# A change to a kernel

A Trainium2 kernel in Tile for eight cores. Each change is traced through the code before it is run; then its result is given, and at the end why.

## The inputs

From the reference program:

~~~python
D_MODEL = 1024
BATCH = 1
SEQ = 256
DEPTH = 2
HEAD_DIM = 64
ATTN_Q_HEADS = 8
ATTN_KV_HEADS = 2
ATTN_GROUP = ATTN_Q_HEADS // ATTN_KV_HEADS
ATTN_WIDTH = ATTN_Q_HEADS * HEAD_DIM
ATTN_KV_WIDTH = ATTN_KV_HEADS * HEAD_DIM
WINDOW = 128
ATTN_BLOCK = 128
RWKV_HEADS = 8
RWKV_WIDTH = RWKV_HEADS * HEAD_DIM
DECAY_LORA = 64
ICLR_LORA = 64
GATE_LORA = 128
RWKV_SIZES = (RWKV_WIDTH, RWKV_WIDTH, RWKV_WIDTH, DECAY_LORA, ICLR_LORA, GATE_LORA)
RWKV_COLS = sum(RWKV_SIZES)
RWKV_LN_EPS = 64e-5
RET_HEADS = 8
RET_WIDTH = RET_HEADS * HEAD_DIM
RET_CHUNK = 128
ROPE_BASE = 10000.0
N_BRANCH = 3
IN_SIZES = (ATTN_WIDTH, ATTN_KV_WIDTH, ATTN_KV_WIDTH, RWKV_COLS,
            RET_WIDTH, RET_WIDTH, RET_WIDTH, RET_WIDTH, N_BRANCH * D_MODEL)
IN_WIDTH = sum(IN_SIZES)
D_FF = -((-8 * D_MODEL) // (3 * 256)) * 256
NORM_EPS = 1e-6
kernel_name = 'hybrid_swa_rwkv7_retention_block'
~~~

The reference program's inputs, by name, type and shape, before any split over the cores:

~~~text
x: bfloat16 [1, 256, 1024]
norm1_g: bfloat16 [2, 1024]
w_in: bfloat16 [2, 1024, 7680]
attn_q_norm_g: bfloat16 [2, 64]
attn_k_norm_g: bfloat16 [2, 64]
attn_sinks: bfloat16 [2, 8]
w_attn_o: bfloat16 [2, 512, 1024]
rwkv_shift_mu: bfloat16 [2, 1792]
rwkv_w0: bfloat16 [2, 512]
rwkv_w2: bfloat16 [2, 64, 512]
rwkv_a0: bfloat16 [2, 512]
rwkv_a2: bfloat16 [2, 64, 512]
rwkv_g2: bfloat16 [2, 128, 512]
rwkv_k_k: bfloat16 [2, 512]
rwkv_k_a: bfloat16 [2, 512]
rwkv_r_k: bfloat16 [2, 8, 64]
rwkv_lnx_g: bfloat16 [2, 512]
rwkv_lnx_b: bfloat16 [2, 512]
w_rwkv_o: bfloat16 [2, 512, 1024]
w_ret_o: bfloat16 [2, 512, 1024]
w_out: bfloat16 [2, 1024, 1024]
norm2_g: bfloat16 [2, 1024]
w_ffn_gate: bfloat16 [2, 1024, 2816]
w_ffn_up: bfloat16 [2, 1024, 2816]
w_ffn_down: bfloat16 [2, 2816, 1024]
~~~

## The kernel

This version passes the check below. Parts that the changes do not touch are left out, as marked.

~~~python
import numpy as np
import ml_dtypes
import concourse.bass as bass
from concourse import mybir
A = mybir.ActivationFunctionType
OP = mybir.AluOpType
AX = mybir.AxisListType
BF = mybir.dt.bfloat16
F32 = mybir.dt.float32
ALL8 = ("core_a", "core_b", "hbm")
GROUPS = [list(range(8))]
L = 2
# ... lines 13 to 23 left out
def _consts():
    i = np.arange(128)
    c = {}
    c["ident"] = np.eye(128)
# ... lines 28 to 32 left out
    for b in (1, 4, 16):
        same = (j[:, None] // (4 * b)) == (j[None, :] // (4 * b))
        lev.append((same & (j[:, None] // b < j[None, :] // b)).astype(np.float64))
    c["lev"] = np.tile(np.concatenate(lev, 1), (2, 1))
    c["idc"] = np.tile(np.eye(64), (2, 2))
# ... lines 38 to 41 left out
    names = ["ident", "mar", "lev", "idc", "nid", "amask"]
# ... lines 43 to 59 left out
def kernel(tc, ins, outs):
    nc = tc.nc
    PE, V, S, G = nc.tensor, nc.vector, nc.scalar, nc.gpsimd
# ... lines 63 to 72 left out
    with es:
# ... lines 74 to 76 left out
        pools = {t: es.enter_context(tc.psum_pool(name=f"p{t}", bufs=b)) for t, b in (("R", 4), ("N", 2), ("B", 2))}
        cnt = [0]
        def sb(shape, dt=BF, tag=None, bufs=None):
            cnt[0] += 1
            kw = {}
            if tag is not None:
                kw["tag"] = tag
            if bufs is not None:
                kw["bufs"] = bufs
            return ap.tile(shape, dt, name=f"t{cnt[0]}", **kw)
        def ps(tag, shape, dt=F32):
            cnt[0] += 1
            return pools[tag].tile(list(shape), dt, name=f"p{tag}{cnt[0]}", tag=tag)
        def mm(o, l, r, start=True, stop=True):
            PE.matmul(o, l, r, start=start, stop=stop)
# ... lines 92 to 104 left out
        ident = idt[:]
        wrm = cp.tile([128, 1], F32, name="wrm")
        V.memset(wrm[:], 0.0)
        S.activation(wrm[:], wrm[:], A.Tanh)
# ... lines 109 to 117 left out
        for r, nme in ((10, "rwkv_w0"), (12, "rwkv_a0"), (14, "rwkv_k_k"), (16, "rwkv_k_a")):
            dmag(out=vrow[r:r + 2, 0:64], in_=ins[nme][:, :])
# ... lines 120 to 124 left out
        for r, nme in ((5, "attn_q_norm_g"), (7, "attn_k_norm_g")):
            dmag(out=vrow2[r:r + 2, 0:64], in_=ins[nme][:, :])
        dmag(out=vrow2[4:5, :], in_=ins["norm1_g"][1:2, bass.ds(pidg * 128, 128)])
        W = []
        def load_front(l, d):
# ... lines 130 to 138 left out
            for nme, k in (("w2", "rwkv_w2"), ("a2", "rwkv_a2")):
                t = d[nme] = wp.tile([128, 64], BF, name=f"{nme}{l}")
                q(out=t[0:64, :], in_=ins[k][l])
                q(out=t[64:128, :], in_=ins[k][l])
        def load_win(l, d):
# ... lines 144 to 150 left out
            d["g2"] = wp.tile([128, 64], BF, name=f"g2{l}")
            dma(out=d["g2"][:], in_=ins["rwkv_g2"][l])
# ... lines 153 to 155 left out
        def load_rest(l, d, after=None):
            def hold(t):
                if after is not None:
                    G.tensor_copy(t[0:1, 0, 0:1], after[0:1, 2:3])
            for b, n in (("wao", "w_attn_o"), ("wto", "w_ret_o"), ("wro", "w_rwkv_o")):
                t = d[b] = wp.tile([128, 8, 128], BF, name=f"{b}{l}")
                src = ins[n][l].rearrange("(h p) c -> p h c", p=64)
                hold(t)
                dma(out=t[0:64], in_=src)
                if n != "w_rwkv_o":
                    dma(out=t[64:128], in_=src)
# ... lines 167 to 182 left out
        for o, nme in ((0, "rwkv_lnx_g"), (64, "rwkv_lnx_b")):
            dma(out=brow[:, :, o:o + 64], in_=ins[nme][:, :].unsqueeze(0))
# ... lines 185 to 205 left out
        pt = ps("N", [128, 8], BF)
        PE.transpose(pt[:], grow[:], ident[0:8, 0:8])
# ... lines 208 to 216 left out
        for k in range(8):
            p = ps("RRRRNNBB"[k], (128, 256), BF)
            for n in range(2):
                PE.transpose(p[:, n * 128:(n + 1) * 128], xn[:, n, k * 128:(k + 1) * 128], ident)
            if k in (2, 4, 6):
                V.tensor_scalar_mul(xTp[0][:, k, 16:272], p[:], gcol[:, k:k + 1])
            else:
                S.activation(xTp[0][:, k, 16:272], p[:], A.Copy, scale=gcol[:, k:k + 1])
            xps.append(p)
        for k in range(8):
            V.scalar_tensor_tensor(xlo[:, k, :], xps[k][:], gcol[:, k:k + 1], xTp[0][:, k, 16:272], OP.mult, OP.subtract)
        for n in range(2):
            S.activation(junk[:], xn[:, n, :], A.Square, accum_out=ss0[:, n:n + 1], scale=1.0 / 32)
        vec = cp.tile([128, 24], F32, name="vec")
        vec2 = cp.tile([128, 9], F32, name="vec2")
# ... lines 232 to 240 left out
        def vec_consts():
            V.tensor_copy(vrow[0:20, 64:128], vrow[0:20, 0:64])
            pt = ps("N", [128, 20], BF)
            PE.transpose(pt[:], vrow[0:20, :], ident[0:20, 0:20])
# ... lines 245 to 247 left out
            V.tensor_scalar(oh[:], vec[:, 16:18], -0.5, 1.0, OP.mult, OP.add)
# ... lines 249 to 254 left out
        def late_consts():
            for l in range(L):
                V.tensor_scalar_mul(rkb[:, l, :], half2[:], vec[:, 18 + l:19 + l])
            pt = ps("N", [128, 9], BF)
            PE.transpose(pt[:], vrow2[:], ident[0:9, 0:9])
            S.copy(vec2[:], pt[:])
            G.tensor_tensor(ggc[:], vec2[:, 5:7], vec2[:, 7:9], OP.mult)
            G.tensor_scalar_mul(ggc[:], ggc[:], 0.125)
            for l in range(L):
                pb_ = ps("N", [128, 129])
                mm(pb_[:], onesb[0:1, :], brow[0:1, l, :])
                t = cp.tile([128, 129], F32, name=f"bb{l}")
                S.copy(t[:], pb_[:])
                bb.append(t)
        xres = cp.tile([128, 256], F32, name="xres0")
        def late_x():
            p = ps("B", (128, 256), BF)
            for n in range(2):
                PE.transpose(p[:, n * 128:(n + 1) * 128], xs_n[:, n, :], ident)
            S.copy(xres[:], p[:])
        def root(ss, eps, w):
            r = sb([128, w], F32, tag=f"rs{w}", bufs=4)
            root_to(r[:], ss, eps)
            return r
# ... lines 279 to 289 stand in the diff
            root_to(r3[:, 1:3], t, 1e-6)
            return r3
        def rows(tag, r3):
            p = ps(tag, [128, 129])
            for n in range(2):
                hn = slice(64 * n, 64 * n + 64)
                mm(p[hn, 1:129], r3[:, 1 + n:2 + n].to_broadcast([128, 64]), identf)
                mm(p[hn, 0:1], r3[:, n:n + 1].to_broadcast([128, 64]), identf[:, 127:128])
            return p
        def rows_all(tag, r3):
            p = ps(tag, [128, 257])
            mm(p[:, 0:1], r3[:, 0:1].to_broadcast([128, 128]), identf[:, 0:1])
            for n in range(2):
                mm(p[:, 1 + 128 * n:129 + 128 * n], r3[:, 1 + n:2 + n].to_broadcast([128, 128]), identf)
            rb = sb([128, 257], F32, tag="rb", bufs=2)
            S.copy(rb[:], p[:])
            return rb
        def rstd_parts(st, r):
            t = sb([128, 1], F32, tag="ssum", bufs=2)
            V.tensor_reduce(t[:], st.rearrange("p r n -> p n r"), axis=AX.X, op=OP.add)
            root_to(r, t[:], 1e-6)
        rstd = rstd_x(ss0[:])
        XO = 16
        PE_ONLY = {mybir.EngineType.PE}
        PE_DVE = {mybir.EngineType.PE, mybir.EngineType.DVE}
        for l in range(L):
            d = W[l]
            xp = xTp[l]
            last = l + 1 == L
            vN = sb([128, 2, 64], BF, tag="vN")
            yo = sb([128, 2, 64], BF, tag="yo")
# ... lines 321 to 329 stand in the diff
                for j, c0 in cols:
                    for k in range(8):
# ... lines 332 to 337 stand in the diff
                proj_c(pA, d["wl"], ((0, 0), (1, 64)))
                if l == 0:
                    proj_c(pB, d["wrkv"], ((0, 64),))
                    vec_consts()
                rb2 = rows("R", rstd)
                proj_c(pB, d["wrkv"], ((1, 0), (2, 128)) if l == 0 else ((0, 64), (1, 0), (2, 128)))
                rbs = sb([128, 129], F32, tag="rb2")
                S.copy(rbs[:], rb2[:])
                hs = []
                def mix(p, j, mrow, dt, nme):
                    h, dd = hs[p]
                    z = sb([128, 128], dt, tag=f"z{nme}")
                    V.scalar_tensor_tensor(z[:], dd[:, j, :], vc(mrow + l), h[:, j, 1:129], OP.mult, OP.add)
                    return z
                hA = sb([128, 2, 129], F32, tag="hA")
                dA = sb([128, 2, 128], F32, tag="dA")
                for j in range(2):
                    V.tensor_tensor(hA[:, j, :], pA[:, j, :], rbs[:], OP.mult)
                for j in range(2):
                    V.tensor_tensor(dA[:, j, :], hA[:, j, 0:128], hA[:, j, 1:129], OP.subtract)
                hs.append((hA, dA))
                zw = mix(0, 0, 0, F32, "w")
                tw = sb([128, 128], BF, tag="tw")
                S.activation(tw[:], zw[:], A.Tanh)
# ... lines 362 to 366 left out
                for a, b in ((0, 1), (1, 3)):
                    V.tensor_tensor(dB[:, a:b, :], hB[:, a:b, 0:128], hB[:, a:b, 1:129], OP.subtract)
                hs.append((hB, dB))
                yield 6 if l == 0 else 0
                if l == 0:
                    late_consts()
                pW = ps("R", (128, 2, 128))
# ... lines 374 to 379 left out
                if l == 0:
                    warm("R", 8)
                th = sb([128, 128], F32, tag="thw")
                S.activation(th[:], pW[:, 0, :], A.Tanh, bias=hf[:, 10 + l:11 + l], scale=0.5)
                ta = sb([128, 128], F32, tag="ta")
                S.activation(ta[:], pW[:, 1, :], A.Tanh, bias=hf[:, 12 + l:13 + l], scale=0.5)
                Q = sb([128, 129], F32, tag="Q")
                G.memset(Q[:, 0:1], 0.0)
                V.tensor_tensor_scan(Q[:, 1:129], onesf[:, 0:128], th[:], 0.0, op0=OP.add, op1=OP.add)
# ... lines 389 to 392 left out
                S.activation(Ee[:], Q[:], A.Exp, bias=qb[:, 0:1], scale=-0.5 * DEC)
                S.activation(Ff[:], Q[:], A.Exp, bias=qb[:, 1:2], scale=0.5 * DEC)
                zk = mix(1, 0, 6, F32, "k")
                kn = sb([128, 128], F32, tag="kn")
                S.activation(kn[:], zk[:], A.Copy, scale=ngk[:, l:l + 1])
                sqk = sb([128, 128], BF, tag="sqk")
                S.activation(sqk[:], kn[:], A.Square)
                zr = mix(1, 1, 4, F32, "r")
                u = sb([128, 128], F32, tag="u")
                V.tensor_scalar(u[:], ta[:], hf[:, 16 + l:17 + l], oh[:, l:l + 1], OP.mult, OP.add)
                kna = sb([128, 128], F32, tag="kna")
                V.scalar_tensor_tensor(kna[:], ta[:], 1.0, kn[:], OP.add, OP.mult)
                ar = sb([128, 2, 128], BF, tag="ar")
                bt = sb([128, 128], BF, tag="bt")
                kt = sb([128, 128], BF, tag="kt")
                V.tensor_tensor(ar[:, 0, :], kn[:], Ee[:, 0:128], OP.mult)
                V.scalar_tensor_tensor(bt[:], kna[:], 0.5, Ff[:, 1:129], OP.mult, OP.mult)
                V.tensor_tensor(ar[:, 1, :], zr[:], Ee[:, 1:129], OP.mult)
                kp = sb([128, 128], F32, tag="kp")
                V.tensor_tensor(kp[:], zk[:], u[:], OP.mult)
                V.tensor_tensor(kt[:], kp[:], Ff[:, 1:129], OP.mult)
                zv = mix(1, 2, 8, BF, "v")
                rkk = sb([128, 128], BF, tag="rkk")
                G.tensor_tensor(rkk[:], zr[:], kp[:], OP.mult)
# ... lines 417 to 423 stand in the diff
                nn = sb([128, 2], F32, tag="nn")
                mm(pn[:, 0:2], sqk[:], half2[:])
                V.tensor_scalar(nn[:], pn[:, 0:2], 1e-24, -1.0, OP.max, OP.mult)
                V.reciprocal(nn[:], nn[:])
                mk = cc("mar").rearrange("p (a t) -> p a t", a=2)
                lv = cc("lev").rearrange("p (b t) -> p b t", b=3)
                NL = sb([128, 2, 3, 64], BF, tag="NL")
                pc = [ps("R", (128, 64)) for n in range(2)]
                for hh in range(2):
                    q = slice(64 * hh, 64 * hh + 64)
                    for n in range(2):
                        hn = slice(64 * n, 64 * n + 64)
                        mm(pc[n][q, :], bt[hn, q], ar[hn, 0, q])
                for n in range(2):
                    V.scalar_tensor_tensor(NL[:, n, 0, :], pc[n][:], nn[:, n:n + 1], lv[:, 0, :], OP.mult, OP.mult)
                for n in range(2):
                    V.scalar_tensor_tensor(NL[:, n, 1:3, :], pc[n][:].unsqueeze(1).to_broadcast([128, 2, 64]),
                                           nn[:, n:n + 1], lv[:, 1:3, :], OP.mult, OP.mult)
                idc = cc("idc").rearrange("p (n t) -> p n t", n=2)
                nid = cc("nid")
                BL = [(n, slice(64 * hh, 64 * hh + 64)) for n in range(2) for hh in range(2)]
                kbN = sb([128, 2, 64], BF, tag="kbN")
                Mk = sb([128, 2, 2, 128], BF, tag="Mk")
                Mb = sb([128, 2, 128], BF, tag="Mb")
                N1 = sb([64, 2, 64], BF, tag="N1")
                def scores(p, src, n, a):
                    hn = slice(64 * n, 64 * n + 64)
                    mm(p[0:64], src[hn, 0:64], ar[hn, a, :])
                    mm(p[64:128, :, 64:128], src[hn, 64:128], ar[hn, a, 64:128])
                    mm(p[64:128, :, 0:64], zer[hn, 0:64], ar[hn, a, 0:64])
                def within(n):
                    hn = slice(64 * n, 64 * n + 64)
                    p = ps("R", (128, 2, 128))
                    scores(p[:, 1:2], bt, n, slice(1, 2))
                    mm(p[0:64, 0, 0:64], bt[hn, 0:64], ar[hn, 0, 64:128])
                    V.scalar_tensor_tensor(Mb[:, n], p[:, 1, :], nn[:, n:n + 1], mk[:, 1, :], OP.mult, OP.mult)
                    V.tensor_scalar_mul(N1[:, n], p[0:64, 0, 0:64], nn[0:64, n:n + 1])
                def keys(n):
                    p = ps("R", (128, 2, 128))
                    scores(p, kt, n, slice(0, 2))
                    V.tensor_tensor(Mk[:, n], p[:], mk, OP.mult)
                def small():
                    pv = ps("R", [128, 2, 128], BF)
                    PE.transpose(pv[:, 0, :], zv[:], ident)
                    PE.transpose(pv[:, 1, 0:64], kt[0:64, :], ident[0:64, 0:64])
                    PE.transpose(pv[:, 1, 64:128], bt[0:64, :], ident[0:64, 0:64])
                    S.copy(vN[:].rearrange("p n f -> p (n f)"), pv[:, 0, :])
                    S.copy(kbN[:, 0, :], pv[:, 1, 0:64])
                    S.activation(kbN[:, 1, :], pv[:, 1, 64:128], A.Copy, scale=nn[:, 0:1])
                def bonus():
                    pn = ps("R", [128, 4])
                    mm(pn[:, 2:4], rkk[:], rkb[:, l, :])
# ... lines 476 to 509 stand in the diff
                            mm(p[q, n, :], PT[q, n, :], Wc[q, n, :])
                        Ac = cmp("iA")
                        S.copy(Ac[:], p[:])
# ... lines 513 to 523 stand in the diff
                    V.tensor_copy(Wc[:], p[:])
                    if b < 2:
                        keys(b)
                    if b == 1:
                        bonus()
                Wf = sb([128, 2, 128], BF, tag="Wf")
                G.memset(Wf[64:128, :, 0:64], 0.0)
                for hh in range(2):
# ... lines 532 to 584 stand in the diff
            vv = sb([128, 2, 128], BF, tag="vv")
            srg = sb([128, 2, 64], F32, tag="srg")
# ... lines 587 to 617 stand in the diff
                    pn_ = ps("B", (128, 448))
# ... lines 619 to 629 stand in the diff
                    S.activation(h[:, 128:448], pn_[:, 128:448], A.Copy, scale=rs)
                    G.tensor_copy(vv[:, n, :], h[:, 256:384])
                    ssq = sb([128, 2], F32, tag="ssq", bufs=2)
                    jk = sb([128, 64], F32, tag="jk", bufs=2)
                    S.activation(jk[:], h[:, 0:64], A.Square, accum_out=ssq[:, 0:1], scale=0.125)
                    S.activation(jk[:], h[:, 64:128], A.Square, accum_out=ssq[:, 1:2], scale=0.125)
                    rq = root(ssq[:], 1e-6, 2)
                    qk = sb([128, 2, 64], F32, tag="qk", bufs=2)
                    G.tensor_tensor(qk[:], h[:, 0:128].rearrange("p (a c) -> p a c", a=2),
                                    rq[:].unsqueeze(2).to_broadcast([128, 2, 64]), OP.mult)
                    hr = h[:, 128:256].rearrange("p (a c) -> p a c", a=2)
                    cs_n = cs[:, n * 128:(n + 1) * 128]
                    t1 = sb([128, 2, 64], F32, tag="rt1", bufs=2)
                    t2 = sb([128, 2, 64], F32, tag="rt2", bufs=2)
                    rk2 = sb([128, 2, 64], BF, tag="rk2", bufs=2)
                    G.tensor_tensor(t1[:], hr, cs_n[:, 0:64].unsqueeze(1).to_broadcast([128, 2, 64]), OP.mult)
                    G.tensor_tensor(t2[:, :, 0:32], hr[:, :, 32:64],
                                    cs_n[:, 64:96].unsqueeze(1).to_broadcast([128, 2, 32]), OP.mult)
                    G.tensor_tensor(t2[:, :, 32:64], hr[:, :, 0:32],
                                    cs_n[:, 96:128].unsqueeze(1).to_broadcast([128, 2, 32]), OP.mult)
                    G.tensor_tensor(rk2[:], t1[:], t2[:], OP.add)
                    tr = sb([128, 64], F32, tag="tr", bufs=2)
                    S.activation(tr[:], h[:, 384:448], A.Tanh, scale=0.5)
                    V.scalar_tensor_tensor(srg[:, n, :], tr[:], 1.0, h[:, 384:448], OP.add, OP.mult)
                    qks.append((qk, rk2))
                def tposes(n):
                    qk, rk2 = qks[n]
                    tk = slice(n * 128, (n + 1) * 128)
# ... lines 658 to 761 stand in the diff
            mgt = sb([128, 2, 8, 128], BF, tag="rxA")
            mg = [mgt[:, n] for n in range(2)]
            x1gt = sb([128, 2, 8, 128], BF, tag="x1g")
            x1g = [x1gt[:, n] for n in range(2)]
            s1 = [sb([128, 8, 1], F32, tag=f"s1{n}") for n in range(2)]
            prt = [sb([128, 8, 128], BF, tag=f"prt{n}") for n in range(2)]
            if last:
                xd = [sb([128, 8, 128], BF, tag=f"fin{n}") for n in range(2)]
                s2 = []
            else:
                xd = [xTp[1][:, :, XO + n * 128:XO + n * 128 + 128] for n in range(2)]
                s2 = [sb([128, 8, 1], F32, tag=f"s2{n}") for n in range(2)]
            dsts = [rva[:], rvt[:]] + [t[:] for t in rvr] + mg + x1g + [t[:] for t in s1 + prt + s2] + [t if not last else t[:] for t in xd]
            ag = dict(repeat="R p f -> S p R f")
            with tc.collective(replica_groups=GROUPS, shared_outs=dsts, sems=len(dsts)) as c:
                nsem = [0]
                def send(dst, src, pat=ag):
                    sem = c.sems[nsem[0]]
                    nsem[0] += 1
                    inc = c.remote_dma_broadcast_einops(dst, src, remote_sem=sem, **pat)
                    c.wait_inc(sem, inc, acquire=[dst])
# ... lines 783 to 802 stand in the diff
                        mm(p, d["wro"][0:64, h, :], rvr[n][:, h, :], h == 0, h == 7)
# ... lines 804 to 822 stand in the diff
                        pass
                    for bi, (rv, wn_, j) in enumerate(((rva, "wao", 0), (rvt, "wto", 2))):
                        for n in range(2):
                            p = ps("BN"[n], (128, 128))
                            for h in range(8):
                                mm(p[:], d[wn_][64 * n:64 * n + 64, h, :], rv[64 * n:64 * n + 64, h, :], h == 0, h == 7)
                            V.scalar_tensor_tensor(acc[bi][:, TK[n]], tgs[j][:, TK[n]], 1.0, p[:], OP.add, OP.mult)
                    for n in range(2):
                        V.tensor_tensor(acc[0][:, TK[n]], acc[0][:, TK[n]], acc[1][:, TK[n]], OP.add)
                def send_x(xf, gcol_, dst, sdst):
                    xg = sb([128, 128], BF, tag="xg", bufs=2)
                    V.tensor_scalar_mul(xg[:], xf, vec2[:, gcol_:gcol_ + 1])
                    sq = sb([128, 128], BF, tag="sqx", bufs=2)
                    S.activation(sq[:], xf, A.Square)
                    p = ps("R", [128, 1])
                    mm(p[:], sq[:], mean1[:])
                    st = sb([128, 1], F32, tag="stx", bufs=2)
                    V.tensor_copy(st[:], p[:])
                    send(dst, xg[:])
                    send(sdst, st[:])
                x1 = sb([128, 256], F32, tag="x1")
# ... lines 844 to 846 left out
                G.memset(r3[:, 0:1], 0.0)
                act = [sb([128, 3, 128], BF, tag=f"act{n}") for n in range(2)]
                pgu, rbf, dps = {}, [None, None], [None, None]
                def wout(n):
                    p = warm("BN"[n], 6 if n == 0 else 2)
                    for k in range(8):
                        mm(p, d["wout"][:, k, :], mg[n][:, k, :], k == 0, k == 7)
                    V.scalar_tensor_tensor(x1[:, TK[n]], p, 0.5, xres[:, TK[n]], OP.mult, OP.add)
# ... lines 855 to 859 left out
                def norm2(n):
                    p = ps("R", [128, 128])
                    mm(p[:], r1s[n][:].to_broadcast([128, 128]), identf)
                    rbf[n] = sb([128, 128], F32, tag="rbf", bufs=2)
                    S.copy(rbf[n][:], p[:])
                def gu(n, j):
                    m = 128 if j < 2 else 96
                    for tag, c0 in (("B", 0), ("N", 352)):
                        p = warm(tag, 8 if (n, j, tag) == (0, 0, "B") else 0)[0:m]
# ... lines 869 to 871 left out
                def glu(n, j):
# ... lines 873 to 876 left out
                    S.activation(th[0:m, :], gs[0:m, :], A.Tanh, scale=0.5)
                    us = sb([128, 128], F32, tag="us", bufs=2)
                    V.tensor_tensor(us[0:m, :], pgu[n, j, "N"], rbf[n][0:m, :], OP.mult)
                    V.scalar_tensor_tensor(gs[0:m, :], th[0:m, :], 1.0, gs[0:m, :], OP.add, OP.mult)
                    V.tensor_tensor(act[n][0:m, j, :], gs[0:m, :], us[0:m, :], OP.mult)
                def down(n, j):
                    m = 128 if j < 2 else 96
                    if j == 0:
                        dps[n] = [ps("R", (128, 4, 128)) for _ in range(2)]
# ... lines 886 to 888 left out
                    if j == 2:
                        part = sb([128, 8, 128], BF, tag="sqp", bufs=2)
                        S.copy(part[:, 0:4, :], dps[n][0][:])
                        V.tensor_copy(part[:, 4:8, :], dps[n][1][:])
                        send(prt[n][:], part[:], dict(rearrange="R p S f -> S p R f"))
                def total(n):
                    p = ps("BN"[n], (128, 128))
                    for k in range(8):
                        if last:
                            mm(p[:], prt[n][:, k, :], ident, k == 0, k == 7)
                        else:
                            mm(p[:], ident, prt[n][:, k, :], k == 0, k == 7)
                    if not last:
                        V.scalar_tensor_tensor(x2[:, TK[n]], p[:], 0.5, x1[:, TK[n]], OP.mult, OP.add)
                        send_x(x2[:, TK[n]], 4, xd[n], s2[n][:])
                    else:
                        fo = sb([128, 128], BF, tag="fo", bufs=2)
                        V.scalar_tensor_tensor(fo[:], p[:], 0.5, x1t[:, TK[n]], OP.mult, OP.add)
                        send(xd[n][:], fo[:])
                        (nc.sync if n == 0 else nc.scalar).dma_start(
                            out=out[0, n * 128:(n + 1) * 128, :], in_=xd[n][:].rearrange("p r f -> p (r f)"))
                with tc.manual_schedule(engines=PE_DVE):
# ... lines 911 to 933 left out
                    if last:
                        p = ps("R", (128, 256))
                        for n in range(2):
                            PE.transpose(p[:, TK[n]], x1[:, TK[n]], identf)
                        S.copy(x1t[:], p[:])
# ... lines 939 to 943 left out
                    if not last:
                        warm("N", 7)
# ... lines 946 to 948 left out
~~~

## The check

Each version is built for the chip and then run in the instruction-level simulator with its race detector on. The run must end, and the outputs must be finite and agree with the reference within bounds. A version can fail by a data race, a semaphore race, a deadlock, NaN or inf, wrong values, a read of memory that it has not written, or a refusal by the build. The simulator fills memory that was never written with NaN and refuses most reads of bytes that still belong to an earlier tile. Tile gives a tile its slot at its first write; tiles of one tag take their slots in the order in which the code first writes them, while other ready work may be reordered; a deadlock over slots is found when the kernel is built.

## Change 1, to the kernel above

~~~diff
--- before.py
+++ after.py
@@ -279,11 +279,11 @@
         def root_to(r, ss, eps):
             G.tensor_scalar_add(r, ss, eps)
             G.tensor_tensor(r, r, mhalf[:, 0:r.shape[-1]], op=OP.pow)
-        def warm(tag, n):
+        def warm(tag, n, w=128):
             p = ps(tag, (128, 512))
             for _ in range(n):
                 mm(p[:, 256:512], ident, onesw[:])
-            return p[:, 0:128]
+            return p[:, 0:w]
         def rstd_x(t):
             r3 = sb([128, 3], F32, tag="r3", bufs=2)
             G.memset(r3[:, 0:1], 0.0)
@@ -321,9 +321,8 @@
             GG = sb([128, 2, 64], F32, tag="GG")
             HH = sb([128, 2, 64], F32, tag="HH")
             bon = sb([128, 2], F32, tag="bon")
-            py = [None, None]
             rbl = []
-            GAP = 2
+            GAP = 99
             if l == 1:
                 load_rest(1, W[1], rstd)
             def proj_c(p, w, cols):
@@ -332,6 +331,11 @@
                         for n in range(2):
                             mm(p[64 * n:64 * n + 64, j, :], w[:, k, c0:c0 + 64],
                                xp[:, k, XO - 1 + 128 * n:XO + 128 + 128 * n], k == 0, k == 7)
+            need, have_g = [0], []
+            def stp():
+                p = warm("R", need[0], 256)
+                need[0] = 0
+                return p
             def rwkv():
                 pA = ps("R", (128, 2, 129))
                 pB = ps("R", (128, 3, 129))
@@ -417,7 +421,7 @@
                 sc = sb([128, 2], F32, tag="sc")
                 G.tensor_copy(sc[64:128, 1:2], Ee[0:64, 128:129])
                 G.tensor_tensor(sc[64:128, 0:1], sc[64:128, 1:2], Ff[64:128, 0:1], OP.mult)
-                yield 2 if l == 0 else 18
+                yield 3 if l == 0 else 17
                 if l == 0:
                     warm("R", 8)
                 pn = ps("R", [128, 4])
@@ -476,34 +480,36 @@
                     V.tensor_copy(bon[:], pn[:, 2:4])
                 def cmp(nme, bufs=2):
                     return sb([128, 2, 64], BF, tag=nme, bufs=bufs)
+                def c2(p):
+                    return p[:, 0:128].rearrange("p (n t) -> p n t", n=2)
                 Wc = Vc = None
                 for b in range(3):
                     N_ = NL[:, :, b, :]
-                    yield 1
-                    p = ps("R", (128, 2, 64))
+                    yield GAP
+                    p = c2(stp())
                     for n, q in BL:
                         mm(p[q, n, :], N_[q, n, :], nid[q, :] if b == 0 else Vc[q, n, :])
                     PT = cmp("iPT")
                     if b == 0:
-                        V.tensor_tensor(PT[:], idc, p[:], OP.subtract)
+                        V.tensor_tensor(PT[:], idc, p, OP.subtract)
                         X = N_
                         Ac = cmp("iA")
                         G.tensor_tensor(Ac[:], NL[:, :, 0, :], idc, OP.add)
                         small()
                     else:
-                        V.tensor_tensor(PT[:], p[:], idc, OP.add)
+                        V.tensor_tensor(PT[:], p, idc, OP.add)
                         p = ps("R", (128, 2, 64))
                         for n, q in BL:
                             mm(p[q, n, :], Vc[q, n, :], N_[q, n, :])
                         X = cmp("iX")
                         S.copy(X[:], p[:])
                     yield GAP
-                    p = ps("R", (128, 2, 64))
+                    p = c2(stp())
                     for n, q in BL:
                         mm(p[q, n, :], X[q, n, :], PT[q, n, :], True, False)
                         mm(p[q, n, :], X[q, n, :], nid[q, :], False, True)
                     Q_ = cmp("iQ")
-                    V.tensor_tensor(Q_[:], p[:], idc, OP.add)
+                    V.tensor_tensor(Q_[:], p, idc, OP.add)
                     if b > 0:
                         p = ps("R", (128, 2, 64))
                         for n, q in BL:
@@ -513,11 +519,11 @@
                     if b < 2:
                         within(b)
                     yield GAP
-                    p = ps("R", (128, 2, 64))
+                    p = c2(stp())
                     for n, q in BL:
                         mm(p[q, n, :], Ac[q, n, :], Q_[q, n, :])
                     Vc, Wc = cmp("iV"), cmp("iW")
-                    S.copy(Vc[:], p[:])
+                    S.copy(Vc[:], p)
                     p = ps("R", (128, 2, 64))
                     for n, q in BL:
                         mm(p[q, n, :], Q_[q, n, :], Ac[q, n, :])
@@ -532,53 +538,61 @@
                     q = slice(64 * hh, 64 * hh + 64)
                     G.tensor_copy(Wf[q, :, q], Wc[q, :, :])
                 yield GAP
-                p = ps("R", (128, 2, 2, 64))
+                p = c2(stp())
                 for n in range(2):
-                    mm(p[64:128, 0, n, :], N1[:, n, :], Vc[0:64, n, :])
+                    mm(p[64:128, n, :], N1[:, n, :], Vc[0:64, n, :])
                 HT = cmp("iX")
-                V.tensor_copy(HT[64:128], p[64:128, 0])
+                V.tensor_copy(HT[64:128], p[64:128])
                 p = ps("R", [128, 64])
                 mm(p[:], Mk[:, 0, 0, :], vN[:, 0, :])
                 rh = sb([128, 64], BF, tag="rh", bufs=2)
                 S.copy(rh[:], p[:])
                 yield GAP
-                p = ps("R", (128, 2, 2, 64))
+                p = c2(stp())
                 for n in range(2):
-                    mm(p[0:64, 0, n, :], HT[64:128, n, :], Wc[64:128, n, :])
-                V.tensor_copy(Wf[0:64, :, 64:128], p[0:64, 0])
+                    mm(p[0:64, n, :], HT[64:128, n, :], Wc[64:128, n, :])
+                V.tensor_copy(Wf[0:64, :, 64:128], p[0:64])
                 yield GAP
-                p = ps("R", [128, 64])
-                mm(p[:], Wf[:, 0, :], rh[:])
+                p = stp()[:, 0:64]
+                mm(p, Wf[:, 0, :], rh[:])
                 sa0 = sb([128, 64], BF, tag="sa", bufs=2)
-                V.tensor_copy(sa0[:], p[:])
-                p = ps("R", [128, 64])
-                mm(p[64:128, :], kbN[:, 0, :], vN[:, 0, :], True, False)
+                V.tensor_copy(sa0[:], p)
                 yield GAP
-                mm(p[64:128, :], kbN[:, 1, :], sa0[:], False, True)
+                p = stp()[:, 0:64]
+                mm(p[64:128], kbN[:, 0, :], vN[:, 0, :], True, False)
+                mm(p[64:128], kbN[:, 1, :], sa0[:], False, True)
                 Sp = sb([128, 64], BF, tag="Sp")
-                V.tensor_scalar_mul(Sp[64:128, :], p[64:128, :], sc[64:128, 0:1])
+                V.tensor_scalar_mul(Sp[64:128, :], p[64:128], sc[64:128, 0:1])
                 y = ps("R", [128, 64])
                 mm(y[:], Mk[:, 0, 1, :], vN[:, 0, :], True, False)
                 mm(y[:], Mb[:, 0, :], sa0[:], False, True)
-                py[0] = y
-                p = ps("R", [128, 64])
-                mm(p[:], Mk[:, 1, 0, :], vN[:, 1, :], True, False)
+                n0 = stat_y(y)
                 yield GAP
-                mm(p[:], ar[64:128, 0, :], Sp[64:128, :], False, True)
+                p = stp()[:, 0:64]
+                mm(p, Mk[:, 1, 0, :], vN[:, 1, :], True, False)
+                mm(p, ar[64:128, 0, :], Sp[64:128, :], False, True)
                 rh = sb([128, 64], BF, tag="rh", bufs=2)
-                V.tensor_copy(rh[:], p[:])
-                y = ps("R", [128, 64])
-                mm(y[:], Mk[:, 1, 1, :], vN[:, 1, :], True, False)
-                mm(y[:], ar[64:128, 1, :], Sp[64:128, :], False, False)
+                V.tensor_copy(rh[:], p)
+                y1 = ps("R", [128, 64])
+                mm(y1[:], Mk[:, 1, 1, :], vN[:, 1, :], True, False)
+                mm(y1[:], ar[64:128, 1, :], Sp[64:128, :], False, False)
                 yield GAP
-                p = ps("R", [128, 64])
-                mm(p[:], Wf[:, 1, :], rh[:])
+                p = stp()[:, 0:64]
+                mm(p, Wf[:, 1, :], rh[:])
                 sa1 = sb([128, 64], BF, tag="sa", bufs=2)
-                V.tensor_copy(sa1[:], p[:])
+                V.tensor_copy(sa1[:], p)
+                yield -1
+                norm_y(0, y, *n0)
                 yield GAP
-                mm(y[:], Mb[:, 1, :], sa1[:], False, True)
-                py[1] = y
+                stp()
+                mm(y1[:], Mb[:, 1, :], sa1[:], False, True)
+                n1 = stat_y(y1)
                 yield GAP
+                send_y(0)
+                yield GAP
+                yield GAP
+                norm_y(1, y1, *n1)
+                send_y(1)
             qT = sb([64, 256], F32, tag="qT")
             kT = sb([64, 256], F32, tag="kT")
             rqk = sb([64, 2, 256], BF, tag="rqk")
@@ -587,31 +601,35 @@
             oN = sb([128, 2, 64], BF, tag="oN")
             rN = sb([128, 2, 64], BF, tag="rN")
             tgs = [sb([128, 256], BF, tag=f"tg{j}") for j in range(3)]
-            snd = {}
             def gates(j):
                 p = ps("B", (128, 256))
                 for k in range(8):
                     mm(p[:], d["wg"][:, k, j * 128:(j + 1) * 128], xp[:, k, XO:XO + 256], k == 0, k == 7)
-                    yield
+                    yield 256
                 g = sb([128, 256], F32, tag="gsc", bufs=2)
                 V.tensor_tensor(g[:], p[:], rbl[0][:, 1:257], OP.mult)
                 S.activation(tgs[j][:], g[:], A.Tanh, scale=0.5)
             def others():
                 rb = rows_all("N", rstd)
                 rbl.append(rb)
-                yield
+                yield 700
                 pG = ps("N", (128, 257))
                 for k in range(8):
                     mm(pG[:], d["wl"][:, k, 128:256], xp[:, k, XO - 1:XO + 256], k == 0, k == 7)
-                    yield
+                    yield 257
                 hg = sb([128, 257], F32, tag="hg")
-                V.tensor_tensor(hg[:], pG[:], rb[:], OP.mult)
                 dgd = sb([128, 256], F32, tag="dgd")
-                V.tensor_tensor(dgd[:], hg[:, 0:256], hg[:, 1:257], OP.subtract)
-                V.scalar_tensor_tensor(dgd[:], dgd[:], vec2[:, l:l + 1], hg[:, 1:257], OP.mult, OP.add)
                 tg = sb([128, 256], BF, tag="tg")
-                S.activation(tg[:], dgd[:], A.Tanh, scale=0.5)
-                V.tensor_scalar(tg[:], tg[:], 0.5, 0.5, OP.mult, OP.add)
+                def gd(i):
+                    if i == 0:
+                        V.tensor_tensor(hg[:], pG[:], rb[:], OP.mult)
+                    elif i == 1:
+                        V.tensor_tensor(dgd[:], hg[:, 0:256], hg[:, 1:257], OP.subtract)
+                    elif i == 2:
+                        V.scalar_tensor_tensor(dgd[:], dgd[:], vec2[:, l:l + 1], hg[:, 1:257], OP.mult, OP.add)
+                        S.activation(tg[:], dgd[:], A.Tanh, scale=0.5)
+                    else:
+                        V.tensor_scalar(tg[:], tg[:], 0.5, 0.5, OP.mult, OP.add)
                 bbl = bb[l]
                 qks = []
                 for n in range(2):
@@ -619,11 +637,13 @@
                     tk = slice(n * 128, (n + 1) * 128)
                     for k in range(8):
                         mm(pn_[:], xp[:, k, XO + n * 128:XO + n * 128 + 128], d["wn"][:, k, :], k == 0, l > 0 and k == 7)
-                        yield
+                        if n == 1 and k % 2 == 1:
+                            gd(k // 2)
+                        yield 448
                     for k in range(8 if l == 0 else 0):
                         mm(pn_[:, 0:128], xlo[:, k, tk], d["wn"][:, k, 0:128], False, k == 7)
                         if k % 4 == 3:
-                            yield
+                            yield 512
                     rs = rstd[:, 1 + n:2 + n]
                     h = sb([128, 448], F32, tag="hN", bufs=2)
                     S.activation(h[:, 0:128], pn_[:, 0:128], A.Copy, scale=rs)
@@ -658,104 +678,107 @@
                     pT = ps("N", [64, 2, 128], F32)
                     for a in range(2):
                         PE.transpose(pT[:, a, :], qk[:, a, :], identf)
+                    pT2 = ps("N", [64, 2, 128], BF)
+                    for a in range(2):
+                        PE.transpose(pT2[:, a, :], rk2[:, a, :], ident)
                     S.copy(qT[:, tk], pT[:, 0, :])
                     S.activation(kT[:, tk], pT[:, 1, :], A.Copy, scale=ggc[0:64, l:l + 1])
-                    pT = ps("N", [64, 2, 128], BF)
-                    for a in range(2):
-                        PE.transpose(pT[:, a, :], rk2[:, a, :], ident)
-                    V.tensor_copy(rqk[:, :, tk], pT[:])
+                    yield 1200
+                    V.tensor_copy(rqk[:, :, tk], pT2[:])
+                P = [sb([128, 256], BF, tag="P", bufs=2) for _ in range(2)]
+                sums = [sb([128, 2], F32, tag="sums", bufs=2) for _ in range(2)]
+                den = [sb([128, 1], F32, tag="den", bufs=2) for _ in range(2)]
+                PT = [sb([128, 2, 128], BF, tag="PT", bufs=2) for _ in range(2)]
                 def attn_scores(n):
                     kw = 128 * (n + 1)
                     ps_ = ps("B", (128, kw))
                     mm(ps_[:], qT[:, n * 128:(n + 1) * 128], kT[:, 0:kw], True, False)
                     mm(ps_[:], ident, cc("amask")[:, 256 - kw:256], False, True)
+                    yield 700
                     mx = sb([128, 1], F32, tag="mx", bufs=2)
                     V.reduce_max(mx[:], ps_[:], axis=AX.X)
                     nm = sb([128, 1], F32, tag="nm", bufs=2)
                     V.tensor_scalar(nm[:], mx[:], bbl[:, 128:129], -1.0, OP.max, OP.mult)
-                    P = sb([128, 256], BF, tag="P", bufs=2)
-                    sums = sb([128, 2], F32, tag="sums", bufs=2)
-                    S.activation(P[:, 0:kw], ps_[:], A.Exp, bias=nm[:], accum_out=sums[:, 0:1])
-                    S.activation(sums[:, 1:2], bbl[:, 128:129], A.Exp, bias=nm[:])
-                    den = sb([128, 1], F32, tag="den", bufs=2)
-                    V.tensor_tensor(den[:], sums[:, 0:1], sums[:, 1:2], OP.add)
-                    V.reciprocal(den[:], den[:])
-                    return P, den
-                def attn_pt(n, P):
+                    S.activation(P[n][:, 0:kw], ps_[:], A.Exp, bias=nm[:], accum_out=sums[n][:, 0:1])
+                    S.activation(sums[n][:, 1:2], bbl[:, 128:129], A.Exp, bias=nm[:])
+                def attn_pt(n):
                     pT = ps("N", [128, 2, 128], BF)
-                    PT = sb([128, 2, 128], BF, tag="PT", bufs=2)
                     for j in range(n + 1):
-                        PE.transpose(pT[:, j, :], P[:, j * 128:(j + 1) * 128], ident)
-                    S.copy(PT[:, 0:n + 1, :], pT[:, 0:n + 1, :])
-                    return PT
-                def attn_out(n, PT, den):
+                        PE.transpose(pT[:, j, :], P[n][:, j * 128:(j + 1) * 128], ident)
+                    S.copy(PT[n][:, 0:n + 1, :], pT[:, 0:n + 1, :])
+                    V.tensor_tensor(den[n][:], sums[n][:, 0:1], sums[n][:, 1:2], OP.add)
+                    V.reciprocal(den[n][:], den[n][:])
+                    yield 200
+                def attn_out(n):
                     po = ps("N", [128, 64])
                     for j in range(n + 1):
-                        mm(po[:], PT[:, j, :], vv[:, j, 0:64], j == 0, j == n)
-                    S.activation(oN[:, n, :], po[:], A.Copy, scale=den[:])
+                        mm(po[:], PT[n][:, j, :], vv[:, j, 0:64], j == 0, j == n)
+                    S.activation(oN[:, n, :], po[:], A.Copy, scale=den[n][:])
+                    yield 128
                 sT = sb([128, 2, 256], BF, tag="sT")
                 def ret_scores(j):
                     ps_ = ps("N", (128, 256))
                     w = 256 - 128 * j
                     mm(ps_[:, 0:w], rqk[:, 1, j * 128:(j + 1) * 128], rqk[:, 0, j * 128:256])
+                    yield 128
                     V.tensor_tensor(sT[:, j, 0:w], ps_[:, 0:w], dmt[:, 0:w], OP.mult)
-                g0, g2 = gates(0), gates(2)
-                def take(g, n):
-                    for _ in range(n):
-                        if next(g, 0) != 0:
-                            yield
-                yield from take(g0, 4)
-                tposes(0)
-                yield
-                yield from take(g0, 5)
-                pg = ps("N", [128, 2, 64])
-                for n in range(2):
-                    mm(pg[:, n, :], tg[:, n * 128:(n + 1) * 128], d["g2"][:])
-                gsb = sb([128, 2, 64], F32, tag="gsb")
-                S.copy(gsb[:], pg[:])
-                tposes(1)
-                yield
-                P0 = attn_scores(0)
-                yield
-                ret_scores(0)
-                yield
-                ret_scores(1)
-                yield
-                P1 = attn_scores(1)
-                yield
-                PT0 = attn_pt(0, P0[0])
-                yield
-                yield from take(g2, 5)
-                for n in range(2):
-                    G.tensor_tensor(GG[:, n, :], gsb[:, n, :], bbl[:, 0:64], OP.mult)
-                    V.scalar_tensor_tensor(HH[:, n, :], vN[:, n, :], bon[:, n:n + 1], bbl[:, 64:128], OP.mult, OP.add)
-                G.tensor_tensor(HH[:], HH[:], gsb[:], OP.mult)
-                yield from take(g2, 2)
-                PT1 = attn_pt(1, P1[0])
-                attn_out(0, PT0, P0[1])
-                yield
                 ro = sb([128, 2, 64], F32, tag="ro")
                 rss = sb([128, 2], F32, tag="rss")
-                for n in range(2):
+                def ret_out(n):
                     po = ps("N", [128, 64])
                     for j in range(n + 1):
                         mm(po[:], sT[:, j, (n - j) * 128:(n - j + 1) * 128], vv[:, j, 64:128], j == 0, j == n)
                     S.copy(ro[:, n, :], po[:])
                     jk = sb([128, 64], F32, tag="jk", bufs=2)
                     S.activation(jk[:], ro[:, n, :], A.Square, accum_out=rss[:, n:n + 1], scale=0.25)
-                rrh = root(rss[:], 4e-6, 2)
-                for n in range(2):
-                    V.scalar_tensor_tensor(rN[:, n, :], ro[:, n, :], rrh[:, n:n + 1], srg[:, n, :], OP.mult, OP.mult)
-                attn_out(1, PT1, P1[1])
-                yield
-                yield from take(g2, 2)
-                for nme, src in (("a", oN), ("t", rN)):
+                    yield 128
+                def send_t(nme, src, dst):
                     p = ps("N", [128, 128], BF)
                     for n in range(2):
                         PE.transpose(p[64 * n:64 * n + 64, :], src[:, n, :], ident)
-                    t = snd[nme] = sb([128, 128], BF, tag=f"snd{nme}")
+                    t = sb([128, 128], BF, tag=f"snd{nme}")
                     S.copy(t[:], p[:])
-                    yield
+                    send(dst, t[:])
+                    yield 128
+                g0, g2 = gates(0), gates(2)
+                def take(g, n):
+                    for _ in range(n):
+                        w = next(g, 0)
+                        if w:
+                            yield w
+                yield from take(g0, 3)
+                yield from tposes(0)
+                yield from take(g0, 6)
+                yield from tposes(1)
+                pg = ps("N", [128, 2, 64])
+                for n in range(2):
+                    mm(pg[:, n, :], tg[:, n * 128:(n + 1) * 128], d["g2"][:])
+                gsb = sb([128, 2, 64], F32, tag="gsb")
+                S.copy(gsb[:], pg[:])
+                yield from attn_scores(0)
+                for n in range(2):
+                    G.tensor_tensor(GG[:, n, :], gsb[:, n, :], bbl[:, 0:64], OP.mult)
+                    V.scalar_tensor_tensor(HH[:, n, :], vN[:, n, :], bon[:, n:n + 1], bbl[:, 64:128], OP.mult, OP.add)
+                G.tensor_tensor(HH[:], HH[:], gsb[:], OP.mult)
+                have_g.append(1)
+                yield from ret_scores(0)
+                yield from ret_scores(1)
+                yield from attn_scores(1)
+                yield from ret_out(0)
+                yield from ret_out(1)
+                rrh = root(rss[:], 4e-6, 2)
+                yield from attn_pt(0)
+                yield from take(g2, 1)
+                yield from attn_out(0)
+                yield from attn_pt(1)
+                for n in range(2):
+                    V.scalar_tensor_tensor(rN[:, n, :], ro[:, n, :], rrh[:, n:n + 1], srg[:, n, :], OP.mult, OP.mult)
+                yield from take(g2, 2)
+                yield from attn_out(1)
+                yield from send_t("t", rN, rvt[:])
+                yield from take(g2, 1)
+                yield from send_t("a", oN, rva[:])
+                yield from take(g2, 5)
             rva = sb([128, 8, 128], BF, tag="rva")
             rvt = sb([128, 8, 128], BF, tag="rvt")
             rvr = [sb([64, 8, 128], BF, tag=f"rvr{n}") for n in range(2)]
@@ -783,20 +806,22 @@
                 TK = [slice(n * 128, (n + 1) * 128) for n in range(2)]
                 acc = [sb([128, 256], F32, tag=f"acc{i}") for i in range(3)]
                 mix = sb([128, 256], BF, tag="mix")
-                def norm_y(n):
+                def stat_y(y):
                     st = sb([128, 6], F32, tag="st", bufs=2)
                     mv = sb([128, 2], F32, tag="mv", bufs=2)
-                    V.bn_stats(st[:], py[n][:])
+                    V.bn_stats(st[:], y[:])
                     V.bn_aggr(mv[:], st[:])
-                    yr = root(mv[:, 1:2], 64e-5, 1)
+                    return mv, root(mv[:, 1:2], 64e-5, 1)
+                def norm_y(n, y, mv, yr):
                     tt = sb([128, 64], F32, tag="ytt", bufs=2)
-                    V.scalar_tensor_tensor(tt[:], py[n][:], mv[:, 0:1], GG[:, n, :], OP.subtract, OP.mult)
+                    V.scalar_tensor_tensor(tt[:], y[:], mv[:, 0:1], GG[:, n, :], OP.subtract, OP.mult)
                     V.scalar_tensor_tensor(yo[:, n, :], tt[:], yr[:], HH[:, n, :], OP.mult, OP.add)
+                def send_y(n):
                     p = ps("R", [64, 128], BF)
                     PE.transpose(p[:], yo[:, n, :], ident)
                     t = sb([64, 128], BF, tag="sndr", bufs=2)
                     S.copy(t[:], p[:])
-                    return t
+                    send(rvr[n][:], t[:])
                 def oproj(n):
                     p = ps("BN"[n], (128, 128))[:]
                     for h in range(8):
@@ -804,19 +829,23 @@
                     V.scalar_tensor_tensor(acc[2][:, TK[n]], tgs[1][:, TK[n]], 1.0, p, OP.add, OP.mult)
                     V.tensor_tensor(mix[:, TK[n]], acc[0][:, TK[n]], acc[2][:, TK[n]], OP.add)
                     send(mg[n], mix[:, TK[n]])
-                with tc.manual_schedule(engines=PE_ONLY):
+                with tc.manual_schedule(engines=PE_DVE):
                     o = others()
                     for gap in rwkv():
-                        for _ in range(gap):
-                            next(o, None)
+                        cols = 0
+                        if gap == GAP:
+                            for _ in range(4):
+                                if cols < 640:
+                                    cols += next(o, 0)
+                            need[0] = max(0, 700 - cols) // 256
+                        elif gap < 0:
+                            while not have_g:
+                                next(o)
+                        else:
+                            for _ in range(gap):
+                                next(o, 0)
                     for _ in o:
                         pass
-                    send(rva[:], snd["a"][:])
-                    send(rvt[:], snd["t"][:])
-                    t = norm_y(0)
-                    send(rvr[0][:], t[:])
-                    t = norm_y(1)
-                    send(rvr[1][:], t[:])
                     if l == 0:
                         late_x()
                     for _ in gates(1):
~~~

### Trace

1. Hunks in order.
 - `warm` gains `w`, and its return slice becomes `p[:, 0:w]`.
 - `py` is dropped and `GAP` goes from 2 to 99.
 - `need`, `have_g` and `stp()` are added. `stp()` takes a 512-column tile of tag "R".
 - The first-phase yields change from 2/18 to 3/17.
 - The chain tiles of `rwkv` come from `stp()`, through `c2` or `[:, 0:64]`.
 - The tail calls `stat_y`, `norm_y` and `send_y` and splits `y` from `y1`.
 - `others` yields column counts, defers the `pG` consumers into `gd(i)`, makes its helpers generators, and sends rvt and rva itself.
 - `norm_y` is split in three.
 - The scheduling block is now `PE_DVE`, with a driver that counts columns.

2. `warm` and `stp`. `p[:, 256:512]` takes the filler and `p[:, 0:256]` the result; 512 fp32 make 2048 bytes, one bank. The Trainium skill's PSUM page says a `first_mm` matmul clears the bits, not the data, of the whole bank in the written quadrants. Filler matmuls precede the real ones on an in-order PE, so no open group loses its bits. Other callers keep the default `w=128`. In `c2`, `p[:, 0:128]` becomes [128, 2, 64], the shape of `idc` and `PT[:]`. Closed.

3. Groups inside one `stp` tile. `X[q] ... True, False` is followed at once by `nid ... False, True` on the same block, so the next block's start clears only a finished group. The new pair `mm(p[64:128], kbN[:, 0, :], ..., True, False)` and `mm(p[64:128], kbN[:, 1, :], sa0[:], False, True)` is adjacent. `y1` stays open across a yield, but it owns its tile and no other matmul targets that bank. HT reads `p[64:128]` for n = 0 and 1, both written; the Wf copy reads `p[0:64]`, both written.

4. Does `others` read `vN` and `bon` before `small()` and `bonus()` write them? Counting `next(o)` for l = 0:
 - 1 is `rows_all`; 2–9 are `pG`; 10–17 are n=0 and 18–19 its `xlo`; 20–27 are n=1 and 28–29 its `xlo`.
 - 30–32 are g0; 33 is tposes(0); 34–38 are the other five g0 yields; 39 is tposes(1); 40 is attn_scores(0).
 - The HH code runs in the 41st.

 `rwkv` spends 6+3 = 9 first. With 448 columns each GAP takes two trips: Y1 10–11, Y2 12–13, Y3 14–15, Y4 16–17, Y5 18–19 (512 each), Y6 20–21. `small()` follows Y1, and `bonus()` follows Y6, after trip 21. 41 is well later.

5. The same for l = 1, without `xlo`: n=1 ends at 25, g0 is 26–28, tposes(0) 29, g0 again 30–34, tposes(1) 35, attn_scores(0) 36, HH in 37. Start is 0+17; Y1 18–19, Y2 20–21, Y3 22–23, Y4 24–25, Y5 26–28 (768), Y6 29 (1200). `bonus()` follows 29, before 37. Closed.

6. Are GG and HH ready for `norm_y(0, ...)`? Continuing l = 0: Y7 22–23, Y8 24–25, Y9 26–27, Y10 28–29, Y11 30–32, Y12 33, Y13 34–36, Y14 37–39, Y15 40. At `yield -1`, `while not have_g: next(o)` runs trip 41, which writes GG and HH and appends. The list is new for each layer, and the flag is set before `o` can run out. Closed by that loop.

7. Constants in l = 0. `late_consts()` runs after trip 6. `bbl = bb[l]` runs in trip 10 and `gd(2)`, which reads `vec2`, in n=1 at k=5. Both come later. `gd` fires at k = 1, 3, 5, 7, so all four pieces run before `pg` reads `tg`.

8. Slots of "N" (2). `pG` now lives from trip 2 until `gd(0)` in n=1. Meanwhile `late_consts` takes its one-at-a-time N tiles from the other slot, each released by `S.copy`. Deadlock? Nothing else takes N before `gd(0)`; `pn_` is tag "B". In `tposes`, `pT` and `pT2` fill both slots, and `pT2` is released by `V.tensor_copy(rqk[:, :, tk], pT2[:])` after the yield. During that yield only `rwkv` runs, which uses "R". Closed.

9. Slots of "B" (2). g0 ends within `take(g0, 6)`: five yields, then the finishing trip. So attn_scores(0) meets a free bank. g2 opens after attn_scores(1) and closes with `take(g2, 5)`, since 1+2+1+5 = 9 covers eight yields and the finish. gates(1) and `late_x` follow.

10. Slots of "R" (4). `y` lives until `norm_y(0)` and `y1` until `norm_y(1)`. Between them run the rh tile, the sa1 tile and the send_y(0) transpose, each read soon, and one `stp` tile that nothing reads. The worst count is y, y1 and one or two more, at most 4, and the older short tiles are released by instructions earlier in program order. No wait points forward.

11. DVE in program order. Does any DVE read wait on something produced only after a later DVE instruction? The printed order writes each operand before its read (steps 4–7), and the slot counts hold, so the program order itself is a valid execution. Small tags: `st` and `mv` have bufs=2 with two live; "rs1" has four; `P`, `sums`, `den`, `PT` have two tiles for two slots.

12. The bare `stp()` before `mm(y1[:], Mb[:, 1, :], sa1[:], ...)`. At that yield l = 0 takes trips 42 (128) and 43 (700): 828 columns, so `need` is 0 and the tile is never written. Is that a fault? A slot is given at the first write, so this tile takes none, and nothing reads it. How the builder treats a tile without accessors is not printed; the Trainium skill does not say. No failure can be shown here.

13. Sends. `send` takes `c.sems[nsem[0]]` in call order, and the order is now set by the fixed interleaving, the same on all cores. There are still four sends in this phase (rvt, rva, rvr0, rvr1), so the total matches `len(dsts)`. Each has its own semaphore and `acquire=[dst]`. `oproj` reads `rvr` after those calls. The rva and rvt sends come after `S.copy(t[:], p[:])`. A semaphore race is not found.

14. Operands and names. `V.bn_stats(st[:], y[:])` reads one PSUM input; `norm_y` reads `y` from PSUM with SBUF `mv` and `GG`, so only one PSUM tensor. No GpSimd instruction gained a PSUM operand. `stat_y`, `norm_y` and `send_y` are defined before the generator first runs. No printed line still uses `py` or `snd`. Every yield of `others` gives a number, so `cols += next(o, 0)` is sound. The diff adds almost no SBUF.

15. Weighing. The riskiest new access is the HH read of `bon` and `vN` in the interleaved order; trip 41 against 21, and 37 against 29, closes it, with `while not have_g` covering the consumer. Slot counts for R, N and B hold in program order. The unwritten `stp()` tile and the hidden body of the collective calls leave some doubt. The forecast is a pass.

Verdict before the run: it passes the check (chance of passing: 83 in 100).

### Result

The version passed the check.

## Why change 1 passed

A near version read memory that it had not written, or went out of bounds:

~~~text
concourse.bass_interp.WorkerFailure: Worker process crashed during simulation: 1 (exit code 1), 2 (exit code 1), 3 (exit code 1), 4 (exit code 1), 5 (exit code 1), 6 (exit code 1), 7 (exit code 1), 8 (exit code 1)
Worker 1 raised RuntimeError: Attempt to read data for sbuf tensor t16_310 (id: 62) accessed memory that's uninitialized
(The other workers' errors are in this exception's `raised`, and on stderr.)
~~~

From that version to this one:

~~~diff
--- before.py
+++ after.py
@@ -323,5 +323,5 @@
             bon = sb([128, 2], F32, tag="bon")
             rbl = []
-            GAP = 2
+            GAP = 99
             if l == 1:
                 load_rest(1, W[1], rstd)
@@ -332,5 +332,5 @@
                             mm(p[64 * n:64 * n + 64, j, :], w[:, k, c0:c0 + 64],
                                xp[:, k, XO - 1 + 128 * n:XO + 128 + 128 * n], k == 0, k == 7)
-            need = [0]
+            need, have_g = [0], []
             def stp():
                 p = warm("R", need[0], 256)
@@ -422,5 +422,5 @@
                 G.tensor_copy(sc[64:128, 1:2], Ee[0:64, 128:129])
                 G.tensor_tensor(sc[64:128, 0:1], sc[64:128, 1:2], Ff[64:128, 0:1], OP.mult)
-                yield 2 if l == 0 else 17
+                yield 3 if l == 0 else 17
                 if l == 0:
                     warm("R", 8)
@@ -582,4 +582,5 @@
                 sa1 = sb([128, 64], BF, tag="sa", bufs=2)
                 V.tensor_copy(sa1[:], p)
+                yield -1
                 norm_y(0, y, *n0)
                 yield GAP
@@ -760,4 +761,5 @@
                     V.scalar_tensor_tensor(HH[:, n, :], vN[:, n, :], bon[:, n:n + 1], bbl[:, 64:128], OP.mult, OP.add)
                 G.tensor_tensor(HH[:], HH[:], gsb[:], OP.mult)
+                have_g.append(1)
                 yield from ret_scores(0)
                 yield from ret_scores(1)
@@ -832,7 +834,15 @@
                     for gap in rwkv():
                         cols = 0
-                        for _ in range(gap):
-                            cols += next(o, 0)
-                        need[0] = max(0, 700 - cols) // 256 if gap == GAP else 0
+                        if gap == GAP:
+                            for _ in range(4):
+                                if cols < 640:
+                                    cols += next(o, 0)
+                            need[0] = max(0, 700 - cols) // 256
+                        elif gap < 0:
+                            while not have_g:
+                                next(o)
+                        else:
+                            for _ in range(gap):
+                                next(o, 0)
                     for _ in o:
                         pass
~~~

The easiest place to break was `norm_y(0, y, *n0)` in layer 0. It reads `GG` and `HH`, which `others()` writes after `attn_scores(0)`, in its 41st `next`. With `yield 3` the count starts at 9, and the fifteen `yield GAP` stops before `norm_y(0)` bring it only to 40. `yield -1` with `while not have_g: next(o)` then takes trip 41, which writes both tiles and reaches `have_g.append(1)`. The read therefore follows its writes in traced order.

The near version had neither `yield -1` nor the `have_g` loop. There `GAP = 2`, so layer 0 made 6 + 2 + 15 × 2 = 38 trips before `norm_y(0)`. `GG` and `HH` were still unwritten, and the run stopped with "accessed memory that's uninitialized". The message gives only `t16_310`; the tile is likely `GG`, the first of the two read. Layer 1 had 17 + 30 = 47 trips against the 37 needed, so by the count only layer 0 fell short.

The deciding rule comes from the code and the message: Tile orders accesses as traced, so a read traced before its tile's write finds nothing written.

On a chip. No chip run of this version is shown, and a pass in the simulator leaves that open.

The trace in hindsight. The forecast was right, and step 6 decided it: "Closed by that loop" holds, since Y15 ends at trip 40 and the loop runs trip 41. The counts of steps 4 and 5 recount the same: 41 and 37 for the HH code, 21 and 29 before `bonus()`.

Step 15 is false in its ranking: "The riskiest new access is the HH read of `bon` and `vN`". That read has 20 trips to spare in layer 0 (41 against 21). `norm_y(0)` without the loop is one trip short, 40 against 41. Step 11's "two live" for `st` and `mv` is also false, though harmless: `norm_y(0, y, *n0)` is traced before `n1 = stat_y(y1)`, so at most one of each is live.

The result settles step 12's open doubt: the bare `stp()` tile with no accessor is accepted. Step 15's remaining doubt, the hidden body of the collective calls, caused no failure.

To carry over. When a driver interleaves two generators by a count or budget, count the trips to each cross-generator read in every layer, and check that a flag or loop forces the writer ahead where the count falls short.
